# A change to a kernel

A Trainium2 kernel in Tile. Each change is traced through the code before it is run; then its result is given, and at the end why.

## The inputs

From the reference program:

~~~python
D_MODEL = 1024
BATCH = 1
SEQ = 512
DEPTH = 2
N_EVEN = (DEPTH + 1) // 2
N_ODD = DEPTH // 2
D_FF = 2816
RMS_EPS = 1e-6
ROPE_THETA = 10000.0
GLA_HEADS = 4
GLA_DK = 64
GLA_DV = 128
GLA_GATE_RANK = 16
GLA_GATE_TAU = 16.0
GLA_CHUNK = 64
POOL_WINDOWS = (2, 4, 8, 16)
POOL_GROUPS = 4
POOL_GROUP_DIM = 128
POOL_DIM = POOL_GROUPS * POOL_GROUP_DIM
ATT_HEADS = 8
ATT_KV_HEADS = 2
ATT_HEAD_DIM = 128
IDX_HEADS = 4
IDX_DIM = 64
TOPK_MAX = 256
Q_BLOCK = 128
EVEN_SIZES = (GLA_HEADS * GLA_DK, GLA_HEADS * GLA_DK, GLA_HEADS * GLA_DV, GLA_HEADS * GLA_DV, GLA_GATE_RANK, POOL_DIM)
EVEN_IN = sum(EVEN_SIZES)
EVEN_SPLITS = tuple(int(s) for s in np.cumsum(EVEN_SIZES)[:-1])
EVEN_MIX = GLA_HEADS * GLA_DV + POOL_DIM
ODD_SIZES = (ATT_HEADS * ATT_HEAD_DIM, ATT_KV_HEADS * ATT_HEAD_DIM, ATT_KV_HEADS * ATT_HEAD_DIM, IDX_HEADS * IDX_DIM, IDX_DIM, IDX_HEADS)
ODD_IN = sum(ODD_SIZES)
ODD_SPLITS = tuple(int(s) for s in np.cumsum(ODD_SIZES)[:-1])
def setup_inputs(seed: int = 0) -> dict:
    key = jax.random.key(seed)
    ks = jax.random.split(key, 20)
    f32 = jnp.float32
    def nrm(k, shape, scale):
        return jax.random.normal(k, shape, f32) * scale
    def gain(k, shape):
        return 1.0 + 0.02 * jax.random.normal(k, shape, f32)
    x = jax.random.normal(ks[0], (BATCH, SEQ, D_MODEL), f32)
    positions = jnp.broadcast_to(jnp.arange(SEQ, dtype=jnp.int32)[None, :], (BATCH, SEQ)).astype(jnp.int32)
    return {
        "x": x,
        "positions": positions,
        "ffn1_norm": gain(ks[1], (DEPTH, D_MODEL)),
        "ffn1_wi": nrm(ks[2], (DEPTH, D_MODEL, 2 * D_FF), D_MODEL ** -0.5),
        "ffn1_wo": nrm(ks[3], (DEPTH, D_FF, D_MODEL), D_FF ** -0.5),
        "mix_norm": gain(ks[4], (DEPTH, D_MODEL)),
        "ffn2_norm": gain(ks[5], (DEPTH, D_MODEL)),
        "ffn2_wi": nrm(ks[6], (DEPTH, D_MODEL, 2 * D_FF), D_MODEL ** -0.5),
        "ffn2_wo": nrm(ks[7], (DEPTH, D_FF, D_MODEL), D_FF ** -0.5),
        "even_w_in": nrm(ks[8], (N_EVEN, D_MODEL, EVEN_IN), D_MODEL ** -0.5),
        "gla_gate_w": nrm(ks[9], (N_EVEN, GLA_GATE_RANK, GLA_HEADS * GLA_DK), GLA_GATE_RANK ** -0.5),
        "gla_gate_b": nrm(ks[10], (N_EVEN, GLA_HEADS * GLA_DK), 0.1),
        "gla_out_norm": gain(ks[11], (N_EVEN, GLA_HEADS * GLA_DV)),
        "pool_w": nrm(ks[12], (N_EVEN, POOL_GROUPS, POOL_GROUP_DIM, POOL_GROUP_DIM), POOL_GROUP_DIM ** -0.5),
        "pool_scale": gain(ks[13], (N_EVEN, POOL_DIM)),
        "even_w_out": nrm(ks[14], (N_EVEN, EVEN_MIX, D_MODEL), EVEN_MIX ** -0.5),
        "odd_w_in": nrm(ks[15], (N_ODD, D_MODEL, ODD_IN), D_MODEL ** -0.5),
        "odd_w_out": nrm(ks[16], (N_ODD, ODD_MIX, D_MODEL), ODD_MIX ** -0.5),
        "final_norm": gain(ks[17], (D_MODEL,)),
    }
def setup_inputs(seed=0):
    import zlib
    import numpy as np
    out = dict(_drawn_inputs(seed))
    spreads = {}
    factors = {'ffn1_norm': 3.321,
     'ffn2_norm': 12.792,
     'gla_gate_b': 2.713,
     'gla_out_norm': 69.184,
     'pool_scale': 48.109,
     'final_norm': 23.562,
     'odd_w_in': 4.149,
     'odd_w_out': 4.071}
    for name, (base, spread) in spreads.items():
        noise = np.random.default_rng([zlib.crc32(name.encode()), seed]).standard_normal(out[name].shape)
        drawn = base * np.exp(spread * noise) if base else spread * noise
        out[name] = __import__('jax').numpy.asarray(drawn.astype(out[name].dtype))
    for name, factor in factors.items():
        out[name] = (out[name] * factor).astype(out[name].dtype)
    return out
~~~

## The kernel

This version passes the check below. Parts that the changes do not touch are left out, as marked.

~~~python
import math
from contextlib import ExitStack
import numpy as np
import concourse.bass as bass
import concourse.tile as tile
from concourse import mybir
from concourse._compat import with_exitstack
F32 = mybir.dt.float32
F32R = mybir.dt.float32r
I32 = mybir.dt.int32
U8 = mybir.dt.uint8
AF = mybir.ActivationFunctionType
ALU = mybir.AluOpType
P = 128
S = 512
D = 1024
KD = D // P
DFF = 2816
NF = DFF // P
HF = NF // 2
WRAW = 2
EPS = 1e-6
NEG_FILL = -3.0e38
NEG_TAKEN = -3.4e38
NEG_BIAS = -1.0e30
LEVELS = (64, 32, 16, 8, 4, 2)
WINDOWS = (2, 4, 8, 16)
MAGIC = 12582912.0
def _parts(value, bits):
    out, r = [], value
    for b in bits:
        q = 2.0 ** (math.floor(math.log2(abs(r))) - b + 1)
        p = math.floor(r / q) * q if b < 24 else r
        out.append(float(np.float32(p)))
        r -= out[-1]
    return out
TWO_PI = 2.0 * math.pi
BIG = TWO_PI * 4096.0
BIG_PARTS = _parts(BIG, (7, 7, 8, 24))
PI_PARTS = _parts(TWO_PI, (10, 10, 24))
C_GAIN = {"f1_0": 0, "mix_0": 8, "f2_0": 16, "f1_1": 24, "mix_1": 32, "f2_1": 40, "fin": 48}
C_GB = 56
C_ON = 58
C_PS = 62
C_INVA = 66
C_INVI = 67
C_SGNA = 68
C_SGNI = 69
C_CNT = 70
NCST = 86
@with_exitstack
def trunk(ctx, tc, xT, pos, wi, wo, wev, walr, gw, pw, wevo, wod, wodx, wodo, cst, cident, cperm, cscan, clev, ccaus,
          out):
    nc = tc.nc
    V, A, G, T = nc.vector, nc.scalar, nc.gpsimd, nc.tensor
    ctx.enter_context(tc.manual_schedule())
    const = ctx.enter_context(tc.tile_pool(name="const", bufs=1))
    wpool = ctx.enter_context(tc.tile_pool(name="wpool", bufs=2))
    hgpool = ctx.enter_context(tc.tile_pool(name="hgpool", bufs=1))
    small = ctx.enter_context(tc.tile_pool(name="small", bufs=2))
    psum = ctx.enter_context(tc.tile_pool(name="psum", bufs=8, space=bass.MemoryType.PSUM))
    nps = [0]
    def bank(name="ps"):
        nps[0] += 1
        return psum.tile([P, S], F32, tag="ps", name=f"{name}{nps[0]}")
    chunks = []
    def ffn_chunks(i):
        for half in range(2):
            chunks.extend((wi[i, half * HF + f], V) for f in range(HF))
            chunks.extend((wo[i, half, c, :, 0:min(16, KD * HF - 16 * c) * P], V) for c in range(6))
    ffn_chunks(0)
    EVEN0 = len(chunks)
    chunks.append((walr, V))
    chunks.extend((wev[c], G if c else V) for c in range(8))
    chunks.extend((wevo[c], V if c > 1 else G) for c in range(4))
    ffn_chunks(1)
    ffn_chunks(2)
    chunks.append((wod[0], V))
    chunks.append((wodx, V))
    chunks.extend((wod[c], G) for c in (1, 6, 2, 3, 4, 5))
    chunks.extend((wodo[c], V if c > 1 else G) for c in range(4))
    ffn_chunks(3)
    halved = {1, EVEN0 + 1}
    raws, parts = {}, {}
    at = {"load": 0, "split": 0, "use": 0}
    def w_tile():
        c = at["load"]
        raws[c] = wpool.tile([P, 2048], F32, tag="wraw", name=f"wr{c}", bufs=WRAW)
        at["load"] += 1
        return raws[c]
    def w_load():
        if at["load"] < len(chunks):
            src = chunks[at["load"]][0]
            nc.sync.dma_start(w_tile()[:, 0:src.shape[-1]], src)
    def w_split(pieces=None, before=None):
        c = at["split"]
        if c >= len(chunks):
            return
        at["split"] += 1
        src, eng = chunks[c]
        hi = wpool.tile([P, 2048], F32R, tag="whi", name=f"wh{c}")
        lo = wpool.tile([P, 2048], F32R, tag="wlo", name=f"wl{c}")
        raw = raws.pop(c)
        parts[c] = (hi, lo)
        if pieces is None:
            n = src.shape[-1] // (2 if c in halved else 1)
            pieces = [(p, p + n) for p in range(0, src.shape[-1], n)]
        for n, (p0, p1) in enumerate(pieces):
            if before is not None:
                before(n)
            A.activation(hi[:, p0:p1], raw[:, p0:p1], AF.Copy)
            eng.tensor_tensor(lo[:, p0:p1], raw[:, p0:p1], hi[:, p0:p1], op=ALU.subtract)
        w_load()
    def w_get():
        at["use"] += 1
        return parts.pop(at["use"] - 1)
    def mm3(ps, st, mv, start, stop):
        T.matmul(ps, st[0], mv[0], start=start, stop=False)
        T.matmul(ps, st[0], mv[1], start=False, stop=False)
        T.matmul(ps, st[1], mv[0], start=False, stop=stop)
    def col(pair, a, b):
        return pair[0][:, a:b], pair[1][:, a:b]
    h = []
    for m in range(KD):
        h.append(const.tile([P, S], F32, name=f"h{m}"))
    hg = [None] * KD
    acc = const.tile([P, S], F32, name="acc")
    R = const.tile([P, S], F32, name="R")
    rcol = const.tile([P, 4], F32, name="rcol")
    cs = const.tile([P, NCST], F32, name="cs")
    ident = const.tile([P, P], F32, name="ident")
    ones = const.tile([P, 2], F32, name="ones")
    dummy = const.tile([P, 1], F32, name="dummy")
    G.memset(ones[:, 0:1], 1.0 / D)
    G.memset(ones[:, 1:2], 1.0 / P)
    G.memset(dummy, 1.0)
    eps = const.tile([P, 1], F32, name="eps")
    G.memset(eps, EPS)
    def table(func):
        A.activation(dummy, dummy, func)
    def rsqrt_cols(dst, ms, n, name):
        m_ = small.tile([P, n], F32, tag="rs_m", name=f"{name}_m")
        V.tensor_scalar(m_, ms, EPS, None, op0=ALU.add)
        s_ = small.tile([P, n], F32, tag="rs_s", name=f"{name}_s")
        A.activation(s_, ms, AF.Sqrt, bias=eps)
        r_ = small.tile([P, n], F32, tag="rs_r", name=f"{name}_r")
        V.reciprocal(r_, s_)
        t_ = small.tile([P, n], F32, tag="rs_t", name=f"{name}_t")
        V.tensor_tensor(t_, r_, r_, op=ALU.mult)
        V.tensor_tensor(t_, t_, m_, op=ALU.mult)
        V.tensor_scalar(t_, t_, -0.5, 1.5, op0=ALU.mult, op1=ALU.add)
        V.tensor_tensor(dst, r_, t_, op=ALU.mult)
    def spread(ps, cols, js=range(4)):
        for j in js:
            T.matmul(ps[:, j * P:(j + 1) * P], cols[:, j:j + 1].to_broadcast([P, P]), ident,
                     start=True, stop=True)
    def post(m, gain):
        gc = cs[:, C_GAIN[gain] + m:C_GAIN[gain] + m + 1]
        hi = hgpool.tile([P, S], F32R, tag=f"hgh{m}", name=f"hgh{m}_{gain}")
        lo = hgpool.tile([P, S], F32R, tag=f"hgl{m}", name=f"hgl{m}_{gain}")
        A.activation(hi, h[m], AF.Copy, scale=gc)
        V.scalar_tensor_tensor(lo, h[m], gc, hi, op0=ALU.mult, op1=ALU.subtract)
        hg[m] = (hi, lo)
    def squares(m, eng=None, a=0, b=S):
        if m == 0:
            A.activation(acc[:, a:b], h[m][:, a:b], AF.Square)
        else:
            sq = small.tile([P, S], F32, tag="sq", name=f"sq{m}")
            A.activation(sq[:, a:b], h[m][:, a:b], AF.Square)
            (eng or G).tensor_tensor(acc[:, a:b], acc[:, a:b], sq[:, a:b], op=ALU.add)
    def norm_a(js=range(4), more=None):
        if more is not None:
            a, b = js[0] * P, js[-1] * P + P
            V.tensor_tensor(acc[:, a:b], acc[:, a:b], more[:, a:b], op=ALU.add)
        st = bank("st")
        for j in js:
            T.matmul(st[:, j:j + 1], acc[:, j * P:(j + 1) * P], ones[:, 0:1], start=True, stop=True)
        a, b = js[0], js[-1] + 1
        rsqrt_cols(rcol[:, a:b], st[:, a:b], b - a, "n")
    def norm_b():
        rb = bank("rb")
        spread(rb, rcol)
        A.activation(R, rb, AF.Copy)
    bg = []
    def bg_step():
        if bg:
            bg.pop(0)()
    def ffn(i, next_gain):
        with tc.tile_pool(name=f"ffn{i}", bufs=1) as fp, tc.tile_pool(name=f"ffnt{i}", bufs=3) as ft:
            def evac(f, gp, up):
                g1 = ft.tile([P, S], F32, tag="g1", name=f"g1_{f}")
                V.tensor_tensor(g1, gp, R, op=ALU.mult)
                A.activation(g1, g1, AF.Silu)
                u1 = ft.tile([P, S], F32, tag="u1", name=f"u1_{f}")
                V.tensor_tensor(u1, up, R, op=ALU.mult)
                V.tensor_tensor(u1, g1, u1, op=ALU.mult)
                hi = fp.tile([P, S], F32R, tag=f"acth{f % HF}", name=f"acth{f}")
                lo = fp.tile([P, S], F32R, tag=f"actl{f % HF}", name=f"actl{f}")
                A.activation(hi, u1, AF.Copy)
                V.tensor_tensor(lo, u1, hi, op=ALU.subtract)
                return hi, lo
            last_ffn = next_gain is None
            if last_ffn:
                y = ft.tile([P, KD, S], F32, tag="y", name="y", bufs=1)
            for half in range(2):
                act, waiting = [], []
                for f in range(half * HF, (half + 1) * HF):
                    w = w_get()
                    gp, up = bank("g"), bank("u")
                    order = [(k, s) for s in range(2) for k in range(KD)]
                    if f == 0:
                        order = [(k, s) for k in range(KD) for s in range(2)]
                    for n, (k, s) in enumerate(order):
                        if f == 1 and n == KD:
                            if i == 0:
                                norm_a()
                                table(AF.Silu)
                            else:
                                norm_b()
                        mm3((gp, up)[s], col(w, k * 256 + s * P, k * 256 + (s + 1) * P), hg[k], k == 0, k == KD - 1)
                    waiting.append((f, gp, up))
                    if f == 0:
                        if i > 0:
                            norm_a()
                            table(AF.Silu)
                    else:
                        if f == 1 and i == 0:
                            norm_b()
                        for x in waiting:
                            act.append(evac(*x))
                        waiting = []
                    w_split()
                    bg_step()
                    bg_step()
# ... lines 235 to 237 left out
                def out_block(ps, m, f, a, b):
                    n = m * HF + f
                    w = wcur[n // 16]
                    mm3(ps[:, a:b], col(w, (n % 16) * P, (n % 16 + 1) * P), (act[f][0][:, a:b], act[f][1][:, a:b]),
                        f == 0, f == HF - 1)
                wcur = {}
                last = half == 1 and next_gain is None
                for m in range(KD - 2 if last else KD):
                    ps = bank("o")
                    for f in range(HF):
                        n = m * HF + f
                        if n % 16 == 0:
                            wcur[n // 16] = w_get()
                        out_block(ps, m, f, 0, S)
                        if n % 16 == 15:
                            w_split()
                            bg_step()
                    V.scalar_tensor_tensor(h[m], ps, 0.5, h[m], op0=ALU.mult, op1=ALU.add)
                    if half == 1:
                        if next_gain is not None:
                            post(m, next_gain)
                        else:
                            A.activation(y[:, m, :], h[m], AF.Copy, scale=cs[:, C_GAIN["fin"] + m:C_GAIN["fin"] + m + 1])
                        squares(m, V if m == KD - 1 else G)
                    if m == KD - 1:
                        w_split()
                        bg_step()
                if last:
                    for c in (4, 5):
                        if c not in wcur:
                            wcur[c] = w_get()
                    pso = [bank("o"), bank("o")]
                    sq7 = small.tile([P, S], F32, tag="sq", name="sq7")
                    def piece(m, a, b, middle=None):
# ... lines 272 to 277 left out
                        if m < KD - 1:
                            squares(m, V, a, b)
                        else:
                            A.activation(sq7[:, a:b], h[m][:, a:b], AF.Square)
                        A.activation(y[:, m, a:b], h[m][:, a:b], AF.Copy,
                                     scale=cs[:, C_GAIN["fin"] + m:C_GAIN["fin"] + m + 1])
                    def final(a, b, pool_m):
                        rb = bank("rb")
                        spread(rb, rcol, range(a // P, b // P))
                        A.activation(R[:, a:b], rb[:, a:b], AF.Copy)
                        for m in range(KD):
                            if m in pool_m:
                                G.tensor_tensor(y[:, m, a:b], y[:, m, a:b], R[:, a:b], op=ALU.mult)
                            else:
                                V.tensor_tensor(y[:, m, a:b], y[:, m, a:b], rb[:, a:b], op=ALU.mult)
                            if m % 4 == 3:
                                nc.sync.dma_start(out[:, m - 3:m + 1, a:b], y[:, m - 3:m + 1, a:b])
# ... lines 295 to 300 left out
    def proj(w, half, fill=()):
        ps = bank("pj")
        fill = list(fill)
        per = -(-len(fill) // KD)
        for k in range(KD):
            mm3(ps, col(w, k * 256 + half * P, k * 256 + (half + 1) * P), hg[k], k == 0, k == KD - 1)
            for x in fill[k * per:(k + 1) * per]:
                x()
        return ps
    def two_banks(name):
        return bank(name + "a"), bank(name + "b")
    def even_mixer():
        with tc.tile_pool(name="ev", bufs=1) as ev, tc.tile_pool(name="evt", bufs=2) as et:
            scan_m = ev.tile([P, S], F32, tag="scan_m", name="scan_m")
            nc.sync.dma_start(scan_m, cscan)
            lev_m = ev.tile([P, len(LEVELS) * 64], U8, name="lev_m")
            lev_f = et.tile([P, len(LEVELS) * 64], F32, tag="dk", name="lev_f")
            nc.sync.dma_start(lev_f, clev)
            gw_sb = ev.tile([16, 256], F32, name="gw_sb")
            nc.sync.dma_start(gw_sb, gw)
            pw_sb = ev.tile([P, 4 * P], F32, name="pw_sb")
            nc.sync.dma_start(pw_sb, pw)
            kb = []
            for i in range(3):
                t = ev.tile([P, 2 * S], F32, tag=f"kb{i}", name=f"kb{i}")
# ... lines 326 to 328 left out
            for i in range(2):
                t = ev.tile([P, 2 * S], F32, name=f"qb{i}")
# ... lines 331 to 333 left out
            heads2 = ev.tile([P, 2], F32, name="heads2")
# ... lines 335 to 337 left out
            alr = ev.tile([16, S], F32, tag="alr", name="alr")
            k_sb = ev.tile([P, 2 * S], F32, name="k_sb")
            q_sb = ev.tile([P, 2 * S], F32, name="q_sb")
            v_sb = ev.tile([P, 4 * S], F32, name="v_sb")
            b = ev.tile([P, 2 * S], F32, name="b")
            az = ev.tile([P, 2 * S], F32, tag="ke", name="az")
            mn = ev.tile([P, 2 * S], F32, tag="qe", name="mn")
            def half_(x, t):
                return x[:, t * S:(t + 1) * S]
            wa = w_get()
            pa = bank("a")
            for k in range(KD):
                mm3(pa, col(wa, k * P, (k + 1) * P), hg[k], k == 0, k == KD - 1)
            w_split()
            wk = w_get()
            pk = [proj(wk, 0)]
            norm_a()
            table(AF.Exp)
            pk.append(proj(wk, 1))
            w_split()
            norm_b()
            wq = w_get()
            V.tensor_tensor(alr, pa[:16, :], R[:16, :], op=ALU.mult)
            pq = [proj(wq, 0)]
# ... lines 362 to 368 left out
            pq.append(proj(wq, 1))
            w_split()
            for t in range(2):
                gb = cs[:, C_GB + t:C_GB + t + 1]
# ... lines 373 to 382 left out
            SD = ev.tile([P, 16 * P], F32, name="SD")
            lev, dkq = {}, {}
            def lev_a(li):
                B = LEVELS[li]
# ... lines 387 to 389 left out
                dk = et.tile([P, 2 * S], F32, tag="dk", name=f"dk{li}")
# ... lines 391 to 397 left out
            def lev_b(li):
                B = LEVELS[li]
                hf = B // 2
                lo = lev[li]
                V.tensor_tensor(kb[li % 3].rearrange("p (n c) -> p n c", c=B)[:, :, 0:hf],
                                k_sb.rearrange("p (n c) -> p n c", c=B)[:, :, 0:hf], lo, op=ALU.mult)
                qv = qbuf[li % 2].rearrange("p (a h n c) -> p a h n c", a=8, h=2, c=hf)
                for hh in range(2):
                    r = slice(64 * hh, 64 * hh + 64)
                    V.tensor_tensor(qv[r, :, hh], q_sb[r].rearrange("p (a n c) -> p a n c", a=8, c=B)[:, :, :, hf:B],
                                    dkq[li][r].rearrange("p (a n c) -> p a n c", a=8, c=hf), op=ALU.mult)
            def lev_mm(li):
                pl = two_banks("lv")
                kt_, qt_ = kb[li % 3], qbuf[li % 2]
                lev[li] = pl
                def one(n):
                    T.matmul(pl[n // 4][:, (n % 4) * P:(n % 4 + 1) * P], kt_[:, n * P:(n + 1) * P], qt_[:, n * P:(n + 1) * P],
                             start=True, stop=True)
                return [lambda n=n: one(n) for n in range(8)]
            def lev_merge(li):
                B = LEVELS[li]
                hf = B // 2
                pl = lev[li]
                mk = lev_m[:, li * 64:(li + 1) * 64].rearrange("p (n c) -> p n c", c=hf)[:, None, :, :].to_broadcast(
                    [P, 8, P // B, hf])
                for t in range(2):
                    V.copy_predicated(
                        SD[:, t * 1024:(t + 1) * 1024].rearrange("p (a n c) -> p a n c", a=8, c=B)[:, :, :, hf:B],
                        mk, pl[t].rearrange("p (a n c) -> p a n c", a=8, c=hf))
            qk = ev.tile([P, 2 * S], F32, tag="ke", name="qk")
            pd = bank("dg")
            def diag():
                def one(n):
                    T.matmul(pd[:, 2 * n:2 * n + 2], qk[:, n * P:(n + 1) * P], heads2, start=True, stop=True)
                return [lambda n=n: one(n) for n in range(8)]
            def diag_merge():
                V.tensor_tensor(SD.rearrange("p (a c) -> p a c", c=P), ident[:, None, :].to_broadcast([P, 16, P]),
                                pd[:, 0:16, None].to_broadcast([P, 16, P]), op=ALU.mult)
# ... lines 436 to 438 left out
            def v_mm(w, kh, j, fill=()):
                per = -(-len(fill) // 4)
                for k in range(4):
                    mm3(pv[j], col(hg[kh * 4 + k], j * P, (j + 1) * P), col(w, k * S, (k + 1) * S),
                        kh == 0 and k == 0, kh == 1 and k == 3)
                    for x in fill[k * per:(k + 1) * per]:
                        x()
            wv = w_get()
            for j in range(4):
                v_mm(wv, 0, j)
            V.tensor_tensor(qk, q_sb, k_sb, op=ALU.mult)
            lev_a(0)
            lev_b(0)
            lev_a(1)
            w_split()
            wv = w_get()
            def v_out(j):
                A.activation(half_(v_sb, j), pv[j], AF.Copy, scale=rcol[:, j:j + 1])
            v_mm(wv, 1, 0, diag())
            lev_b(1)
            lev_a(2)
            v_out(0)
            diag_merge()
            v_mm(wv, 1, 1, lev_mm(0))
            lev_a(3)
            lev_b(2)
            v_out(1)
            v_mm(wv, 1, 2, lev_mm(1))
            lev_merge(0)
            lev_b(3)
            lev_a(4)
            v_out(2)
            v_mm(wv, 1, 3, lev_mm(2))
            lev_merge(1)
            lev_b(4)
            lev_a(5)
            v_out(3)
            w_split()
            pm, pps = [], []
            def pool_mm(gi, wt, fill):
                return proj(wt, gi % 2, fill)
            def pool_a(gi, pu):
                up_ = et.tile([P, 16 + S], F32, tag="upad", name=f"upad{gi}")
                G.memset(up_[:, 0:16], 0.0)
                V.tensor_tensor(up_[:, 16:], pu, R, op=ALU.mult)
                return up_
            def pool_b(gi, up_):
                w = WINDOWS[gi]
                cur, sh = up_, 1
                while sh < w:
                    nx = et.tile([P, 16 + S], F32, tag=f"pool{sh in (1, 4)}", name=f"pl{gi}_{sh}", bufs=1)
# ... lines 490 to 492 left out
                pp = ev.tile([P, S], F32, tag=f"pp{gi}", name=f"pp{gi}")
# ... lines 494 to 496 left out
                pps.append(pp)
            wt = w_get()
            pu0 = pool_mm(0, wt, lev_mm(3))
            lev_merge(2)
# ... lines 501 to 503 left out
            up0 = pool_a(0, pu0)
            w_split()
            pool_b(0, up0)
            aa = ev.tile([P, 32], F32, name="aa")
# ... lines 508 to 513 left out
            ae = ev.tile([P, 32], F32, name="ae")
# ... lines 515 to 517 left out
            ke = ev.tile([P, 2 * S], F32, tag="ke", name="ke")
            qe = ev.tile([P, 2 * S], F32, tag="qe", name="qe")
# ... lines 520 to 525 left out
            V.tensor_tensor(ke, ke, k_sb, op=ALU.mult)
            wt = w_get()
            pu2 = pool_mm(2, wt, lev_mm(5))
            lev_merge(4)
# ... lines 530 to 533 left out
            up2 = pool_a(2, pu2)
            w_split()
            up3 = pool_a(3, pu3)
            p1 = two_banks("n1")
            def near(hh, t, j):
                r = slice(64 * hh, 64 * hh + 64)
                T.matmul(p1[hh][0:64, t * 256 + j * 64:t * 256 + j * 64 + 64],
                         ke[r, t * S + 2 * j * 64:t * S + 2 * j * 64 + 64],
                         qe[r, t * S + (2 * j + 1) * 64:t * S + (2 * j + 2) * 64], start=True, stop=True)
            nears = [lambda hh=hh, t=t, j=j: near(hh, t, j) for hh in range(2) for t in range(2) for j in range(4)]
            sdv = SD.rearrange("p (a c) -> p a c", c=P)
            def near_out():
                for hh in range(2):
                    A.activation(sdv[0:64, hh:16:2, 64:128],
                                 p1[hh][0:64, :].rearrange("p (a c) -> p a c", c=64), AF.Copy)
# ... lines 549 to 551 left out
            for t in range(2):
                fk = ev.tile([P, 2 * S], F32, tag=f"kb{t}", name=f"far{t}")
# ... lines 554 to 569 left out
                def two(hh, j):
                    r = slice(64 * hh, 64 * hh + 64)
                    T.matmul(p2[hh][:, j * P:(j + 1) * P], far[("k2a", "k2b")[j], t][r], far[("q2a", "q2b")[j], t][r],
                             start=True, stop=True)
                def five(hh, j):
                    r = slice(64 * hh, 64 * hh + 64)
                    T.matmul(p5[hh][:, j * 256:(j + 1) * 256], far["k5", t][r, j * P:(j + 1) * P],
                             far["q5", t][r], start=True, stop=True)
                return [lambda x=x, hh=hh, j=j: x(hh, j) for x in (two, five) for hh in range(2) for j in range(2)]
            for hd in range(4):
                if hd % 2 == 0:
                    wt = w_get()
                pg = proj(wt, hd % 2, nears if hd == 0 else far_mm(0) if hd == 3 else ())
                if hd == 0:
                    near_out()
                sg = ev.tile([P, S], F32, name=f"sgate{hd}")
# ... lines 586 to 588 left out
                if hd % 2 == 1:
                    w_split()
            table(AF.Sqrt)
            SA, SB = [], []
            for a_ in range(4):
                SA.append(hgpool.tile([P, S], F32, tag=f"hgl{a_}", name=f"SA{a_}"))
                SB.append(hgpool.tile([P, 256], F32, tag=f"hgh{a_ + 4}", name=f"SB{a_}"))
            def far_out(t):
                p2, p5 = pf[t]
                for hh in range(2):
                    a_ = hh * 2 + t
                    A.activation(SA[a_][:, 0:128], p2[hh][:, 0:128], AF.Copy)
                    V.tensor_copy(SA[a_][:, 384:512], p2[hh][:, 128:256])
                    A.activation(SA[a_][:, 128:384], p5[hh][:, 0:256], AF.Copy)
                    V.tensor_copy(SB[a_], p5[hh][:, 256:512])
            far_out(0)
            for gi in range(4):
# ... lines 606 to 608 left out
                hi = ev.tile([P, S], F32R, tag=("alr", "scan_m", "mixph2", "mixph3")[gi], name=f"mixph{gi}")
                lo = ev.tile([P, S], F32R, tag=f"pp{gi}", name=f"mixpl{gi}")
# ... lines 611 to 618 left out
            def head(hd):
                hi = (hd % 2) * 2 + hd // 2
                po = bank("oh")
                def sd(j):
                    a_ = (hd // 2 * 4 + j) * 2 + hd % 2
                    return SD[:, a_ * P:(a_ + 1) * P]
                def vs(j):
                    return v_sb[:, j * S + hd * P:j * S + (hd + 1) * P]
# ... lines 627 to 632 left out
                sq = small.tile([P, S], F32, tag="sq", name=f"osq{hd}")
                A.activation(sq, po, AF.Square)
                sqs.append(sq)
                V.scalar_tensor_tensor(sgs[hd], po, cs[:, C_ON + hd:C_ON + hd + 1], sgs[hd], op0=ALU.mult, op1=ALU.mult)
            def head_stat(hd):
                for j in range(4):
                    T.matmul(stat[:, hd * 4 + j:hd * 4 + j + 1], sqs[hd][:, j * P:(j + 1) * P], ones[:, 1:2],
                             start=True, stop=True)
# ... lines 641 to 648 left out
            def eo_pool(m):
                if m % 2 == 0:
                    wts[m // 2] = w_get()
                peo[m] = bank("eo")
                for n in range(4, 8):
                    c0 = (m % 2) * 1024 + n * P
                    mm3(peo[m], col(wts[m // 2], c0, c0 + P), pm[n - 4], n == 4, False)
            eo_pool(0)
            head_stat(3)
            orr = ev.tile([P, 16], F32, name="orr")
# ... lines 659 to 662 left out
            for hd in range(4):
# ... lines 664 to 666 left out
                hl = ev.tile([P, 2 * S], F32R, tag=("kb0", "kb1", "kb2", "ke")[hd], name=f"mixo{hd}")
# ... lines 668 to 671 left out
            for m in range(KD):
# ... lines 673 to 679 left out
                if m % 2 == 1:
                    w_split()
                squares(m, V if m == KD - 1 else G)
    tabs = {}
    def rope_tables(rp, rt):
        pi_ = rt.tile([P, S], I32, name="pos_i")
        nc.sync.dma_start(pi_, bass.AP(tensor=pos.tensor, offset=pos.offset, ap=[[0, P], [1, S]]))
        pf = rt.tile([P, S], F32, name="pos_f")
        bg.append(lambda: V.tensor_copy(pf, pi_))
        halfpi = rt.tile([P, 1], F32, name="halfpi")
        V.memset(halfpi, math.pi / 2)
        def one(nm, ci, cg):
            co = rp.tile([P, S], F32, tag=f"cos{nm}", name=f"cos{nm}")
            si = rp.tile([P, S], F32, tag=f"sin{nm}", name=f"sin{nm}")
            tabs[nm] = (co, si)
            r = rt.tile([P, S], F32, name=f"ang{nm}")
            n = rt.tile([P, S], F32, name=f"turn{nm}")
            s_ = rt.tile([P, S], F32, name=f"hs{nm}")
            bg.append(lambda: V.tensor_scalar(r, pf, cs[:, ci:ci + 1], None, op0=ALU.mult))
            def turns(unit):
                V.tensor_scalar(n, r, 1.0 / unit, MAGIC, op0=ALU.mult, op1=ALU.add)
                V.tensor_scalar(n, n, -MAGIC, None, op0=ALU.add)
            def less(c):
                V.scalar_tensor_tensor(r, n, -c, r, op0=ALU.mult, op1=ALU.add)
            for unit, pts in ((BIG, BIG_PARTS), (TWO_PI, PI_PARTS)):
                bg.append(lambda unit=unit: turns(unit))
                for c in pts:
                    bg.append(lambda c=c: less(c))
            def sines():
                A.activation(s_, r, AF.Sin, scale=0.5)
                A.activation(r, r, AF.Abs)
                A.activation(n, r, AF.Sin, scale=-0.5, bias=halfpi)
            bg.append(sines)
            def outs():
                V.scalar_tensor_tensor(si, n, cs[:, cg:cg + 1], s_, op0=ALU.mult, op1=ALU.mult)
                A.activation(s_, s_, AF.Square)
                V.tensor_scalar(co, s_, -2.0, 1.0, op0=ALU.mult, op1=ALU.add)
            bg.append(outs)
        one("i", C_INVI, C_SGNI)
        one("a", C_INVA, C_SGNA)
    def odd_mixer():
        with tc.tile_pool(name="od", bufs=1) as od, tc.tile_pool(name="odt", bufs=2) as ot:
            caus = od.tile([P, P], F32, name="caus")
            nc.sync.dma_start(caus, ccaus)
            qki = od.tile([P, 4 * S], F32, tag="x8", name="qki")
            qi = [qki[:, 0:S], qki[:, S:2 * S]]
            ki = qki[:, 2 * S:3 * S]
            perm = qki[:, 3 * S:3 * S + 3 * P]
            nc.sync.dma_start(perm, cperm)
            def tmp(tag, bufs, name):
                return ot.tile([P, S], F32, tag=tag, name=name, bufs=bufs)
            def part(ps, w, half, ks, width=256):
                for k in ks:
                    c0 = k * width + half * P
                    mm3(ps, col(w, c0, c0 + P), hg[k], k == 0, k == KD - 1)
            lo_k, hi_k = range(4), range(4, 8)
            wqi = w_get()
            pqi = [proj(wqi, 0)]
            norm_a()
            qx = [tmp("pr", 8, "qx0")]
            A.activation(qx[0], pqi[0], AF.Copy)
            pqi.append(proj(wqi, 1))
            qx.append(tmp("pr", 8, "qx1"))
            A.activation(qx[1], pqi[1], AF.Copy)
            w_split()
            pqs = [bank("qs")]
            T.matmul(pqs[0], perm[:, 0:P], qx[0], start=True, stop=True)
            norm_b()
            cosi, sini = tabs["i"]
            cosa, sina = tabs["a"]
            V.tensor_tensor(cosi, cosi, R, op=ALU.mult)
            V.tensor_tensor(sini, sini, R, op=ALU.mult)
            G.tensor_tensor(sina, sina, R, op=ALU.mult)
            def rope_i(dst, x, xs):
                m2 = tmp("pth", 4, "m2")
                V.tensor_tensor(dst, x, cosi, op=ALU.mult)
                V.tensor_tensor(m2, xs, sini, op=ALU.mult)
                V.tensor_tensor(dst, dst, m2, op=ALU.add)
            wx = w_get()
            pki = bank("ki")
            part(pki, wx, 0, lo_k, P)
            pqs.append(bank("qs"))
            T.matmul(pqs[1], perm[:, 0:P], qx[1], start=True, stop=True)
            part(pki, wx, 0, hi_k, P)
            rope_i(qi[0], qx[0], pqs[0])
            rope_i(qi[1], qx[1], pqs[1])
            V.tensor_tensor(cosa, cosa, R, op=ALU.mult)
            kx = tmp("pr", 8, "kx")
            A.activation(kx[0:68], pki[0:68], AF.Copy)
            table(AF.Exp)
            w_split()
            sums = []
            def rope_sums(eng=G):
                for dst, xs in sums:
                    eng.tensor_tensor(dst, dst, xs, op=ALU.add)
                sums.clear()
            def rope_a(dst, ps):
                xs = tmp("pth", 4, "xs")
                A.activation(xs[0:64], ps[64:128], AF.Copy)
                A.activation(xs[64:128], ps[0:64], AF.Copy)
                V.tensor_tensor(dst, ps, cosa, op=ALU.mult)
                G.tensor_tensor(xs, xs, sina, op=ALU.mult)
                sums.append((dst, xs))
            kr, qr = [], []
            wt = w_get()
            pk0 = bank("pj")
            part(pk0, wt, 0, lo_k)
            pkd, pks = bank("kd"), bank("ks")
            T.matmul(pkd, perm[0:64, P:2 * P], kx[0:64], start=True, stop=True)
            T.matmul(pks, perm[0:64, 2 * P:3 * P], kx[0:64], start=True, stop=True)
            pwi = bank("wi")
            for j in range(4):
                T.transpose(pwi[:, j * 4:j * 4 + 4], kx[64:68, j * P:(j + 1) * P], ident[64:68, 64:68])
            part(pk0, wt, 0, hi_k)
            rope_i(ki, pkd, pks)
            wiS = od.tile([P, 16], F32, name="wiS")
            for j in range(4):
                V.tensor_scalar(wiS[:, j * 4:j * 4 + 4], pwi[:, j * 4:j * 4 + 4], rcol[:, j:j + 1], 0.0625,
                                op0=ALU.mult, op1=ALU.mult)
            kr.append(rp.tile([P, S], F32, tag="cosi", name="kr0"))
            kr.append(rp.tile([P, S], F32, tag="sini", name="kr1"))
            rope_a(kr[0], pk0)
            isc = {}
            def index(j):
                n = (j + 1) * P
                sc = od.tile([P, n], F32, name=f"isc{j}")
                for hd in range(4):
                    r = slice(64 * (hd % 2), 64 * (hd % 2) + 64)
                    pl = bank("lg")
                    T.matmul(pl[:, 0:n], qi[hd // 2][r, j * P:(j + 1) * P], ki[r, 0:n], start=True, stop=True)
                    rl = tmp("pr", 8, f"rl{j}_{hd}")
                    A.activation(rl[:, 0:n], pl[:, 0:n], AF.Relu)
                    wc = wiS[:, j * 4 + hd:j * 4 + hd + 1]
                    if hd == 0:
                        V.tensor_scalar(sc, rl[:, 0:n], wc, 0.0, op0=ALU.mult, op1=ALU.add)
                    else:
                        V.scalar_tensor_tensor(sc, rl[:, 0:n], wc, sc, op0=ALU.mult, op1=ALU.add)
                G.affine_select(sc[:, j * P:n], sc[:, j * P:n], pattern=[[-1, P]], compare_op=ALU.is_ge,
                                fill=NEG_FILL, base=0, channel_multiplier=1)
                isc[j] = sc
            def choose(js):
                m8s = {}
                for j in js:
                    m8s[j] = ot.tile([P, 8], F32, tag=f"m8{j}", name=f"m8_{j}_{len(rounds)}")
                    V.max(m8s[j], isc[j])
                for j in js:
                    V.match_replace(out=isc[j], in_to_replace=m8s[j], in_values=isc[j], imm_value=NEG_TAKEN)
            for j in (1, 2, 3):
                index(j)
            rounds = [(1, 3)] * 8 + [(1, 2)] * 8 + [(2, 3)] * 8
            def choose_some(n):
                for _ in range(min(n, len(rounds))):
                    choose(rounds.pop(0))
            bias = {0: caus}
            ovh, ovl = [], []
            for g in range(2):
                t = od.tile([P, 4 * S], F32R, tag=("x8", "oTh1")[g], name=f"oTh{g}")
                ovh.append(t.rearrange("p (a c) -> p a c", c=S))
                t = od.tile([P, 4 * S], F32R, name=f"oTl{g}")
                ovl.append(t.rearrange("p (a c) -> p a c", c=S))
            probs = {}
            def scores(j, g):
                n = (j + 1) * P
                prs = []
                for r in range(4):
                    hd = g * 4 + r
                    ps = bank("sc")
                    T.matmul(ps[:, 0:n], qr[hd][:, j * P:(j + 1) * P], kr[g][:, 0:n], start=True, stop=True)
                    per = (4, 2, 1, 1)[j]
                    if r % per == 0:
                        both = tmp("pr", 8, f"pr{j}_{hd}")
                    pr = both[:, (r % per) * n:(r % per + 1) * n]
                    mx = ot.tile([P, 1], F32, tag="mx", name=f"mx{j}_{hd}", bufs=4)
                    V.tensor_tensor_reduce(out=pr[:, 0:n], in0=ps[:, 0:n], in1=bias[j], op0=ALU.add, op1=ALU.min,
                                           scale=-(P ** -0.5), scalar=3.0e38, accum_out=mx)
                    sm = ot.tile([P, 1], F32, tag="sm", name=f"sm{j}_{hd}", bufs=8)
                    A.activation(pr[:, 0:n], pr[:, 0:n], AF.Exp, scale=-1.0, bias=mx, accum_out=sm)
                    prs.append((pr, sm))
                for pr, sm in prs:
                    V.reciprocal(sm, sm)
                    if j < 2:
                        A.activation(pr[:, 0:n], pr[:, 0:n], AF.Copy, scale=sm)
                    else:
                        G.tensor_scalar(pr[:, 0:n], pr[:, 0:n], sm, 0.0, op0=ALU.mult, op1=ALU.add)
                probs[j, g] = [x[0] for x in prs]
            ptbs = {}
            def turn(j, g):
                prs = probs.pop((j, g))
                ptbs[j, g] = []
                for s_ in range(j + 1):
                    pt = bank("pt")
                    for r in range(4):
                        T.transpose(pt[:, r * P:(r + 1) * P], prs[r][:, s_ * P:(s_ + 1) * P], ident)
                    ph = ot.tile([P, S], F32R, tag="pth", name=f"pth{j}_{g}_{s_}", bufs=4)
                    pl = ot.tile([P, S], F32R, tag="ptl", name=f"ptl{j}_{g}_{s_}", bufs=4)
                    A.activation(ph, pt, AF.Copy)
                    V.tensor_tensor(pl, pt, ph, op=ALU.subtract)
                    ptbs[j, g].append((ph, pl))
            def values(j, g):
                pts = ptbs.pop((j, g))
                po = bank("po")
                for s_ in range(j + 1):
                    mm3(po, col(v_sb, s_ * 256 + g * P, s_ * 256 + (g + 1) * P), pts[s_], s_ == 0, s_ == j)
                oh = ovh[g][:, :, j * P:(j + 1) * P]
                pov = po.rearrange("p (a c) -> p a c", c=P)
                A.activation(oh, pov, AF.Copy)
                V.tensor_tensor(ovl[g][:, :, j * P:(j + 1) * P], pov, oh, op=ALU.subtract)
            v_sb = (od.tile([P, 4 * 256], F32R, name="v_hi"), od.tile([P, 4 * 256], F32R, name="v_lo"))
            def v_tile(j):
                ps = bank("v")
                for k in range(KD):
                    mm3(ps[:, 0:256], col(hg[k], j * P, (j + 1) * P), col(wv, k * 256, (k + 1) * 256),
                        k == 0, k == KD - 1)
                hi, lo = col(v_sb, j * 256, (j + 1) * 256)
                A.activation(hi, ps[:, 0:256], AF.Copy, scale=rcol[:, j:j + 1])
                V.scalar_tensor_tensor(lo, ps[:, 0:256], rcol[:, j:j + 1], hi, op0=ALU.mult, op1=ALU.subtract)
            wts, pso = {}, {}
            def oo(m, a, b_):
                if m % 2 == 0 and m // 2 not in wts:
                    wts[m // 2] = w_get()
                if (m, a) not in pso:
                    pso[m, a] = bank("oo")
                for k in range(KD):
                    mm3(pso[m, a][:, a:b_], col(wts[m // 2], (m % 2) * 1024 + k * P, (m % 2) * 1024 + (k + 1) * P),
                        (ovh[k // 4][:, k % 4, a:b_], ovl[k // 4][:, k % 4, a:b_]), k == 0, k == KD - 1)
                V.tensor_tensor(h[m][:, a:b_], pso[m, a][:, a:b_], h[m][:, a:b_], op=ALU.add)
            pk1 = proj(wt, 1)
            choose_some(3)
            rope_a(kr[1], pk1)
            rope_sums()
            w_split()
            wv = w_get()
            for j in range(4):
                v_tile(j)
                choose_some(2 if j == 3 else 1)
            w_split()
            def make_bias(j):
                G.tensor_scalar(isc[j], isc[j], NEG_TAKEN, NEG_BIAS, op0=ALU.is_gt, op1=ALU.mult)
                bias[j] = isc[j]
            after = {3: [(make_bias, 1)], 5: [(scores, 0, 0)], 6: [(turn, 0, 0), (scores, 1, 0), (make_bias, 2), (make_bias, 3)],
                     7: [(values, 0, 0), (turn, 1, 0)]}
            for t in range(8):
                if t % 2 == 0:
                    wt = w_get()
                ps = proj(wt, t % 2)
                qr.append(od.tile([P, S], F32, name=f"qr{t}"))
                rope_a(qr[t], ps)
                choose_some(3 if t < 2 else 2)
                if t % 2 == 1:
                    rope_sums(V if t in (3, 7) else G)
                    w_split()
                for fn, *args in after.get(t, ()):
                    fn(*args)
            for fn, *args in ((scores, 2, 0), (values, 1, 0), (scores, 0, 1), (scores, 1, 1), (turn, 2, 0), (turn, 0, 1), (values, 2, 0), (turn, 1, 1), (values, 0, 1),
                              (values, 1, 1), (scores, 3, 0), (oo, 0, 0, 256), (scores, 2, 1),
                              (turn, 3, 0), (oo, 1, 0, 256), (values, 3, 0), (scores, 3, 1),
                              (turn, 2, 1), (oo, 2, 0, 256), (values, 2, 1), (turn, 3, 1),
                              (oo, 3, 0, 256), (values, 3, 1)):
                fn(*args)
            for m in range(KD):
                if m < 4:
                    oo(m, 256, 512)
                else:
                    oo(m, 0, 512)
                post(m, "f2_1")
                if m % 2 == 1:
                    w_split()
                squares(m, V if m == KD - 1 else G)
    V.memset(R, 0.0)
    nc.sync.dma_start(h[0], xT[:, 0, :])
    nc.sync.dma_start(cs, cst)
    raw0 = w_tile()
    first = [(0, 256), (256, 512), (512, 1024), (1024, 1536), (1536, 2048)]
    for n, (p0, p1) in enumerate(first):
        nc.sync.dma_start(raw0[:, p0:p1], chunks[0][0][:, p0:p1])
        for m in ((1,), (2,), (3, 4), (5, 6), (7,))[n]:
            nc.sync.dma_start(h[m], xT[:, m, :])
    w_load()
    nc.sync.dma_start(ident, cident)
    warm = bank("warm")
    for n in range(3):
        T.matmul(warm, R[:, 0:P], R, start=n == 0, stop=n == 2)
    w_split(first, lambda n: [post(m, "f1_0") for m in ((0,), (1,), (2, 3), (4, 5), (6, 7))[n]])
    table(AF.Sqrt)
    w_split()
    for m in range(KD):
        squares(m, V)
    ffn(0, "mix_0")
    even_mixer()
    rp = ctx.enter_context(tc.tile_pool(name="rope", bufs=1))
    with tc.tile_pool(name="ropet", bufs=1) as rt:
        rope_tables(rp, rt)
        ffn(1, "f1_1")
    assert not bg
    ffn(2, "mix_1")
    odd_mixer()
    ffn(3, None)
def _cols(v):
    return np.asarray(v).reshape(-1, P).T
def _ktile(w):
    k = w.shape[0] // P
    return np.ascontiguousarray(w.reshape(k, P, -1).transpose(1, 0, 2).reshape(P, -1))
def _constants():
    f = np.float32
    c = np.zeros((P, NCST), f)
    inva = (10000.0 ** (-np.arange(0, 128, 2) / 128)).astype(f)
    invi = (10000.0 ** (-np.arange(0, 64, 2) / 64)).astype(f)
    p = np.arange(P)
    c[:, C_INVA] = inva[p % 64]
    c[:, C_INVI] = invi[p % 32]
    c[:, C_SGNA] = np.where(p % 128 < 64, -2, 2)
    c[:, C_SGNI] = np.where(p % 64 < 32, -2, 2)
    c[:, C_CNT:C_CNT + 16] = (1.0 / np.arange(1, 17)).astype(f)[None]
    scan = np.ones((P, S), f)
    scan[:, ::64] = 0
    lev = np.zeros((P, len(LEVELS), 64), f)
    for li, B in enumerate(LEVELS):
        hf = B // 2
        m = (p[:, None] // B == np.arange(P // B)[None]) & (p[:, None] % B < hf)
        lev[:, li] = np.repeat(m[:, :, None], hf, 2).reshape(P, 64)
    caus = np.where(np.arange(P)[None] <= p[:, None], 0, NEG_BIAS).astype(f)
    e = np.eye(P, dtype=f)
    swap = p + np.where(p % 64 < 32, 32, -32)
    perm = np.concatenate([e[:, swap], e[:, p % 64], e[:, swap % 64]], 1)
    return c, e, np.ascontiguousarray(perm), scan, lev.reshape(P, -1), caus
def _layout(i):
    i = {k: np.asarray(v) for k, v in i.items()}
    a = {}
    a["xT"] = np.ascontiguousarray(i["x"][0].T.reshape(KD, P, S).transpose(1, 0, 2))
    a["pos"] = np.ascontiguousarray(i["positions"][0])
    wis, wos = [], []
    for l in range(2):
        for n in ("ffn1", "ffn2"):
            w = i[n + "_wi"][l].reshape(KD, P, 2, NF, P)
            wis.append(w.transpose(3, 1, 0, 2, 4).reshape(NF, P, 2048))
            w = i[n + "_wo"][l].reshape(2, HF, P, KD, P)
# ... lines 1016 to 1029 left out
    def outw(w):
        t = w.reshape(KD, P, 4, 2, P).transpose(2, 1, 3, 0, 4)
        return np.ascontiguousarray(t.reshape(4, P, 2048))
    a["wevo"] = outw(i["even_w_out"][0])
    w = i["odd_w_in"][0]
    a["wod"] = np.stack([_ktile(w[:, 1536:1792]), _ktile(w[:, 1024:1280])]
                        + [_ktile(w[:, 256 * t:256 * t + 256]) for t in range(4)] + [_ktile(w[:, 1280:1536])])
    a["wodx"] = _ktile(np.pad(w[:, 1792:1860], ((0, 0), (0, P - 68))))
# ... lines 1038 to 1049 left out
_ORDER = ["xT", "pos", "wi", "wo", "wev", "walr", "gw", "pw", "wevo", "wod", "wodx", "wodo",
          "cst", "cident", "cperm", "cscan", "clev", "ccaus"]
def kernel(**inputs):
# ... lines 1053 to 1055 left out
    lay = _layout(inputs)
    arrays, args = {}, []
    for name in _ORDER:
        a = np.ascontiguousarray(lay[name])
        arrays[f"in_{name}_dram"] = a
        args.append(nc.dram_tensor(f"in_{name}_dram", a.shape, mybir.dt.from_np(a.dtype), kind="ExternalInput").ap())
    o = nc.dram_tensor("out_0_dram", (P, KD, S), F32, kind="ExternalOutput").ap()
    with tile.TileContext(nc) as tc:
        trunk(tc, *args, o)
    r = _run(nc, [arrays], core_ids=[0])
    y = r.results[0]["out_0_dram"]
    return np.ascontiguousarray(y.transpose(2, 1, 0).reshape(1, S, D))
~~~

## The check

Each version is built for the chip and then run in the instruction-level simulator with its race detector on. The run must end, and the outputs must be finite and agree with the reference within bounds. A version can fail by a data race, a semaphore race, a deadlock, NaN or inf, wrong values, a read of memory that it has not written, or a refusal by the build. The simulator fills memory that was never written with NaN and refuses most reads of bytes that still belong to an earlier tile. Tile gives a tile its slot at its first write; tiles of one tag take their slots in the order in which the code first writes them, while other ready work may be reordered; a deadlock over slots is found when the kernel is built.

## Change 1, to the kernel above

~~~diff
--- before.py
+++ after.py
@@ -77,7 +77,7 @@
     ffn_chunks(2)
     chunks.append((wod[0], V))
     chunks.append((wodx, V))
-    chunks.extend((wod[c], G) for c in (1, 6, 2, 3, 4, 5))
+    chunks.extend((wod[c], V if c == 6 else G) for c in range(1, 7))
     chunks.extend((wodo[c], V if c > 1 else G) for c in range(4))
     ffn_chunks(3)
     halved = {1, EVEN0 + 1}
@@ -774,7 +774,7 @@
                     eng.tensor_tensor(dst, dst, xs, op=ALU.add)
                 sums.clear()
             def rope_a(dst, ps):
-                xs = tmp("pth", 4, "xs")
+                xs = small.tile([P, S], F32, tag="sq", name="xs")
                 A.activation(xs[0:64], ps[64:128], AF.Copy)
                 A.activation(xs[64:128], ps[0:64], AF.Copy)
                 V.tensor_tensor(dst, ps, cosa, op=ALU.mult)
@@ -908,33 +908,29 @@
             rope_a(kr[1], pk1)
             rope_sums()
             w_split()
-            wv = w_get()
-            for j in range(4):
-                v_tile(j)
-                choose_some(2 if j == 3 else 1)
-            w_split()
             def make_bias(j):
                 G.tensor_scalar(isc[j], isc[j], NEG_TAKEN, NEG_BIAS, op0=ALU.is_gt, op1=ALU.mult)
                 bias[j] = isc[j]
-            after = {3: [(make_bias, 1)], 5: [(scores, 0, 0)], 6: [(turn, 0, 0), (scores, 1, 0), (make_bias, 2), (make_bias, 3)],
-                     7: [(values, 0, 0), (turn, 1, 0)]}
+            after = {4: [(scores, 0, 0)], 5: [(turn, 0, 0), (make_bias, 1)], 6: [(scores, 1, 0)], 7: [(turn, 1, 0)]}
             for t in range(8):
                 if t % 2 == 0:
                     wt = w_get()
                 ps = proj(wt, t % 2)
                 qr.append(od.tile([P, S], F32, name=f"qr{t}"))
                 rope_a(qr[t], ps)
-                choose_some(3 if t < 2 else 2)
+                for fn, *args in after.get(t, ()):
+                    fn(*args)
+                choose_some((3, 3, 3, 2, 2, 2, 2, 2)[t])
                 if t % 2 == 1:
                     rope_sums(V if t in (3, 7) else G)
                     w_split()
-                for fn, *args in after.get(t, ()):
-                    fn(*args)
-            for fn, *args in ((scores, 2, 0), (values, 1, 0), (scores, 0, 1), (scores, 1, 1), (turn, 2, 0), (turn, 0, 1), (values, 2, 0), (turn, 1, 1), (values, 0, 1),
-                              (values, 1, 1), (scores, 3, 0), (oo, 0, 0, 256), (scores, 2, 1),
-                              (turn, 3, 0), (oo, 1, 0, 256), (values, 3, 0), (scores, 3, 1),
-                              (turn, 2, 1), (oo, 2, 0, 256), (values, 2, 1), (turn, 3, 1),
-                              (oo, 3, 0, 256), (values, 3, 1)):
+            wv = w_get()
+            for fn, *args in ((v_tile, 0), (choose_some, 2), (make_bias, 2), (make_bias, 3), (v_tile, 1), (scores, 0, 1), (scores, 1, 1),
+                              (v_tile, 2), (values, 0, 0), (turn, 0, 1), (scores, 2, 0), (v_tile, 3), (values, 1, 0), (turn, 1, 1),
+                              (values, 0, 1), (scores, 2, 1), (turn, 2, 0), (values, 1, 1),
+                              (scores, 3, 0), (values, 2, 0), (oo, 0, 0, 256), (turn, 2, 1), (scores, 3, 1),
+                              (oo, 1, 0, 256), (w_split,), (values, 2, 1), (turn, 3, 0), (oo, 2, 0, 256), (values, 3, 0),
+                              (oo, 3, 0, 256), (turn, 3, 1), (values, 3, 1)):
                 fn(*args)
             for m in range(KD):
                 if m < 4:
~~~

### Trace

1. The hunks in order.
   - Chunk list: `wod` goes from order 1,6,2,3,4,5 to 1..6, and chunk 6 subtracts on V instead of G (tags `wraw`, `whi`, `wlo`).
   - `rope_a`: `xs` moves from tag `pth` (4 slots) to `small` tag `sq` (2 slots), same shape and dtype.
   - The V projection (`wv = w_get()`, four `v_tile`, five `choose_some` rounds, one `w_split`) leaves its place before the q loop. `v_tile` and a `w_split` reappear in the final list.
   - `after` gets new entries, run before `choose_some` and `rope_sums`; the round counts become (3,3,3,2,2,2,2,2).
   - The final list is reordered (tags `pr`, `pth`, `ptl`, `ps`, `x8`).

2. Do the gets still match the chunks? Gets in code order: `wqi`=wod[0], `wx`=wodx, `wt`=wod[1], then t=0,2,4,6 take wod[2..5], then `wv`=wod[6], then `oo` takes wodo. The new list is 0, x, 1, 2, 3, 4, 5, 6, wodo. They agree, and `_ktile(w[:, 1280:1536])` at index 6 is the v block. `v_tile` reads `wv` from the closure after its assignment.

3. Do the splits stay two ahead with two `whi`/`wlo` slots? The split after `pk1` makes wod[3] in wod[1]'s slot. The splits at t=1,3,5,7 make wod[4], wod[5], wod[6] and wodo[0], in the slots of wod[2..5], whose last matmuls come just before. `oo(0)` gets wodo[0], already split. `(w_split,)` after `oo(1)` makes wodo[1] in wod[6]'s slot, whose readers are the four earlier `v_tile` calls. `oo(2)` then gets wodo[1]. In the last loop m=1 splits wodo[2] after `oo(0,256,512)` and `oo(1,256,512)`, m=3 splits wodo[3], and m=4 and 6 get them. No get precedes its split.

4. Can `xs` with two slots block? `sums` holds each `xs` until `rope_sums`. kr[0] and kr[1] use two, then `rope_sums()` frees both. t=0 and t=1 use two, and `rope_sums` at t=1 comes before t=2 writes. At t=5, G runs `make_bias(1)` before the sums; that waits only for V's rounds of t≤4, and A's write of t=6 waits on G. At t=7 the sums are on V. No A instruction ahead of these sums needs a later `xs`. The last `squares` of ffn(2) finish their `sq` tiles before kr[0], and those of the final loop start after t=7. At most two are live.

5. Are the top-k rounds finished before each bias? Each j has 16 rounds; those of j=1 are the first 16 in `rounds`. Running count: 3 after `pk1`, then t=0: 6, t=1: 9, t=2: 12, t=3: 14, t=4: 16. `make_bias(1)` runs at t=5, before its own rounds, with 16 done. Then 18, 20, 22 by t=7, and `(choose_some, 2)` gives 24. `make_bias` of 2 and 3 comes next, so both are complete. `scores(1, 0)` at t=6 finds `bias[1]`; `scores(2, *)` and `scores(3, *)` come after theirs.

6. Are the score operands ready? `scores(0,0)` at t=4 reads qr[0..3]; the sums of t=3 were issued earlier, and kr[0] was summed after `pk1`. `scores(1,0)` at t=6 is the same. `scores(*,1)` come after the loop, so after the sums of t=7. Tile tracks these read-after-write edges.

7. Are v and the outputs written before use? `values(0,0)` follows `v_tile` 0 to 2 and needs only tile 0. `values(1,0)` and later ones follow `v_tile(3)`. `oo(0,0,256)` needs j=0,1 of both groups: `values` (0,0), (1,0), (0,1), (1,1) are all earlier in the list. The 256..512 columns need j=2,3: (2,0), (2,1), (3,0), (3,1) are all before the last loop. `post(m, "f2_1")` reuses the hg slots after all projections and v tiles.

8. Slots of `pr` (8). Tiles per call are 1, 2, 4, 4 for j=0..3. By the list's start the (0,0) and (1,0) tiles are turned. Then scores(0,1): 1, scores(1,1): 3, turn(0,1): 2, scores(2,0): 6, turn(1,1): 4, scores(2,1): 8, turn(2,0): 4, scores(3,0): 8, turn(2,1): 4, scores(3,1): 8, turn(3,0): 4, turn(3,1): 0. The peak is exactly 8. `mx` and `sm` are consumed inside each call.

9. Slots of `pth`/`ptl` (4 each). turn(0,0): 1. turn(1,0): 3. values(0,0): 2. turn(0,1): 3. values(1,0): 1. turn(1,1): 3. values(0,1): 2. turn(2,0) asks for 3, that is 5, while values(1,1), which frees two, stands after it in the code. Is that a deadlock?

10. Follow it. The first two tiles of turn(2,0) fit. The third `A.activation(ph, pt, AF.Copy)` and third subtract on V wait until values(1,1) has read the (1,1) tiles. On PE the order is the transposes of s_=0,1,2, then values(1,1). Those transposes need probs(2,0), scaled on G earlier, and three banks. values(1,1) needs `v_sb`, the (1,1) pairs already written by A and V, and a bank for `po`.
    - Banks: the third pt holds one of 8. The other pt banks are released by A and V work ahead of the stuck pair, as are those of scores(2,1) and values(0,1). So a bank for `po` is obtainable.
    - Nothing PE needs up to values(1,1) lies behind the stuck A or V instruction, so PE advances, the two slots free, and A and V go on. The write order within the tag (code order) is kept.
    The wait points forward in code order but closes no cycle. It does rely on the build letting PE work proceed while A and V stand, which the stated rule about other ready work allows.

11. The rest of these tags: values(1,1): 3, values(2,0): 0, turn(2,1): 3, values(2,1): 0, turn(3,0): 4, values(3,0): 0, turn(3,1): 4, values(3,1): 0. No further excess. `m2` of `rope_i` is long released.

12. Engine legality and space. `xs` keeps its shape and engines; V reads SBUF for chunk 6's subtract; no GpSimd operand is in PSUM. No tile is added, so space does not grow. `ovh[0]` (tag `x8`) is still first written after the last reads of `qki` in `index`. PSUM groups have their own banks, so the Trainium skill's warning about two engines on one bank stays met by Tile's dependencies. The omitted lines do not touch these names.

13. Weighing. Order of chunks, rounds, biases, v tiles and outputs all close. The riskiest access is the third `ph`/`pl` of turn(2,0), the fifth of four slots. It closes because `values(1,1)` on PE depends on nothing behind it. A strictly code-ordered slot allocator would make it a deadlock; that is the remaining risk. The forecast is a pass.

Verdict before the run: it passes the check (chance of passing: 68 in 100).

### Result

The version passed the check.

## Why change 1 passed

A near version deadlocked:

~~~text
DeadlockException: Deadlock detected!
Tile wr125_8861 (needed by I-8862, InstDMACopy from kernel.py::94) is waiting for a slot of tag 'wraw' of pool 'wpool' (bufs=2); all of that tag's slots are held by wr123_8578, wr124_8715.
Tile pth1_0_1_8839 (needed by I-8841, InstActivation from kernel.py::875) is waiting for a slot of tag 'pth' of pool 'odt' (bufs=4); all of that tag's slots are held by pth0_0_0_8692, pth1_0_0_8830, xs_8743, xs_8820.
If the tiles on a line above must be live at the same time, raise bufs= for their tag or give some of them another tag.
  line 1059, in kernel: with tile.TileContext(nc) as tc:
~~~

From that version to this one:

~~~diff
--- before.py
+++ after.py
@@ -775,5 +775,5 @@
                 sums.clear()
             def rope_a(dst, ps):
-                xs = tmp("pth", 4, "xs")
+                xs = small.tile([P, S], F32, tag="sq", name="xs")
                 A.activation(xs[0:64], ps[64:128], AF.Copy)
                 A.activation(xs[64:128], ps[0:64], AF.Copy)
~~~

The place most easily broken is t=7. There the `after` entry `7: [(turn, 1, 0)]` runs before `rope_sums(V if t in (3, 7) else G)`, and `values(0, 0)` now stands after the loop, behind three `v_tile` calls.

In the near version `xs` used tag `pth`, with 4 slots. At that point `pth0_0_0` is held until `values(0, 0)`, two `xs` (likely those of t=6 and t=7) are held until the sums, and the first tile of `turn(1, 0)` takes the last slot. The second, `pth1_0_1`, is a fifth. The message names exactly these four holders.

The cycle follows from the code. `A.activation(ph, pt, AF.Copy)` stands. `V.tensor_tensor(pl, pt, ph, op=ALU.subtract)` waits for it, ahead of the sums on V that would free the `xs` slots. `values(0, 0)` needs `v_tile`, whose copy is later work on A. The `wraw` wait is likely a consequence, since later splits need A too.

The line `xs = small.tile([P, S], F32, tag="sq", name="xs")` takes the two `xs` out of `pth`. Three of its four slots are then used at t=7, and `sq` holds two of two. The rule comes from the message: a tag's slots must cover the tiles that must be live together.

On a chip. No chip run of this version is shown, and a pass in the simulator leaves that open.

The trace in hindsight. The forecast was right. 

Steps 4 and 9 decided it: "At most two are live" for `xs`, and "turn(1,0): 3" for `pth`. Their sum, five on a four-slot tag, is the near version's fault. The trace never formed that sum, nor noted that `turn(1, 0)` precedes the sums at t=7; step 13 named `turn(2,0)` as the riskiest access instead.

The recounts hold: 24 rounds, `pr` peaking at 8, and five `pth` tiles asked for at `turn(2,0)`. The pass settles the doubt left in steps 10 and 13: that fifth tile builds, because `values(1,1)` on PE needs nothing behind the waiting A and V instructions. Step 10 had rested partly on a guess about the build.

To carry over. When a reorder moves a tile's reader past other users of the same tag, count all live tiles of that tag at each new request. Then check whether the instruction that frees a slot stands behind the waiting one on its engine, or, like the sums here, behind an instruction of another engine that waits for it.
